# A change to a kernel

A Trainium2 kernel in Tile for eight cores. Each change is traced through the code before it is run; then its result is given, and at the end why.

## The inputs

From the reference program:

~~~python
D_MODEL = 1024
BATCH = 1
SEQ = 2048
DEPTH = 1
GRID_W = 64
CTX_LEN = 256
HEAD_DIM = 64
ATT_W = D_MODEL // 2
NA_HEADS = ATT_W // HEAD_DIM
NA_ROWS_MAX = 8
NA_COLS = 16
NA_QCOLS = 16
SG_W = D_MODEL // 4
SG_GROUPS = 4
SG_CHUNK = 128
CV_W = D_MODEL // 4
CV_GROUPS = 4
CV_KERNEL = 31
MIX_W = ATT_W + SG_W + CV_W
N_IN = 3 * ATT_W + 2 * SG_W + 2 * CV_W
D_FF = 256 * ((8 * D_MODEL // 3 + 255) // 256)
FFN_KERNEL = 3
EPS = 1e-6
NEG_INF = -1e30
kernel_name = "hybrid_natten_gmlp_conformer_dit"
_drawn_inputs = setup_float32
def setup_float32(seed: int = 0) -> dict:
    key = jax.random.key(0)
    ks = jax.random.split(key, 24)
    D = D_MODEL
    def n(k, shape, s):
        return jax.random.normal(k, shape, jnp.float32) * s
    return {
        "x": n(ks[0], (BATCH, SEQ, D), 1.0),
        "c": n(ks[1], (BATCH, D), 1.0),
        "ctx": n(ks[2], (BATCH, CTX_LEN, D), 1.0),
        "c_ctx": n(ks[3], (D,), 1.0),
        "ada_w": n(ks[4], (DEPTH, D, 6 * D), 0.5 * D ** -0.5),
        "ada_b": n(ks[5], (DEPTH, 6 * D), 0.02),
        "norm1_g": 1.0 + n(ks[6], (DEPTH, D), 0.05),
        "w_in": n(ks[7], (DEPTH, D, N_IN), D ** -0.5),
        "na_rpb": n(ks[8], (DEPTH, NA_HEADS, 2 * NA_ROWS_MAX - 1, 2 * NA_COLS - 1), 0.5),
        "sg_norm_g": 1.0 + n(ks[9], (DEPTH, SG_W), 0.05),
        "sg_norm_b": n(ks[10], (DEPTH, SG_W), 0.02),
        "sg_w": n(ks[11], (DEPTH, SG_GROUPS, SG_CHUNK, SG_CHUNK), SG_CHUNK ** -0.5),
        "sg_b": 1.0 + n(ks[12], (DEPTH, SG_GROUPS, SG_CHUNK), 0.1),
        "cv_w": n(ks[13], (DEPTH, CV_KERNEL, CV_W), CV_KERNEL ** -0.5),
        "cv_b": n(ks[14], (DEPTH, CV_W), 0.02),
        "cv_norm_g": 1.0 + n(ks[15], (DEPTH, CV_W), 0.05),
        "cv_norm_b": n(ks[16], (DEPTH, CV_W), 0.02),
        "w_out": n(ks[17], (DEPTH, MIX_W, D), MIX_W ** -0.5),
        "norm2_g": 1.0 + n(ks[18], (DEPTH, D), 0.05),
        "ffn_w_up": n(ks[19], (DEPTH, D, 2 * D_FF), D ** -0.5),
        "ffn_conv_w": n(ks[20], (DEPTH, FFN_KERNEL, D_FF), FFN_KERNEL ** -0.5),
        "ffn_conv_b": n(ks[21], (DEPTH, D_FF), 0.02),
        "ffn_w_down": n(ks[22], (DEPTH, D_FF, D), D_FF ** -0.5),
        "final_norm_g": 1.0 + n(ks[23], (D,), 0.05),
    }
def setup_float32(seed=0):
    import zlib
    import numpy as np
    out = dict(_drawn_inputs(seed))
    spreads = {}
    factors = {'ctx': 3.263,
     'norm1_g': 4.757,
     'na_rpb': 7.868,
     'sg_norm_g': 8.0,
     'sg_norm_b': 22.964,
     'sg_b': 5.053,
     'cv_b': 48.034,
     'cv_norm_g': 51.378,
     'cv_norm_b': 174.631,
     'norm2_g': 3.609,
     'ffn_conv_b': 26.999}
    for name, (base, spread) in spreads.items():
        noise = np.random.default_rng([zlib.crc32(name.encode()), seed]).standard_normal(out[name].shape)
        drawn = base * np.exp(spread * noise) if base else spread * noise
        out[name] = __import__('jax').numpy.asarray(drawn.astype(out[name].dtype))
    for name, factor in factors.items():
        out[name] = (out[name] * factor).astype(out[name].dtype)
    return out
def setup_inputs():
    return {k: jnp.asarray(v).astype(jnp.bfloat16) for k, v in setup_float32(0).items()}
~~~

## The kernel

This version passes the check below. Parts that the changes do not touch are left out, as marked.

~~~python
import contextlib
import numpy as np
import ml_dtypes
import concourse.bass as bass
import concourse.tile as tile
from concourse import mybir
from concourse.libnrt import (
    PhysicalAddress,
    get_dma_mask_from_physical,
    logical_to_physical_core_id,
)
F32 = mybir.dt.float32
BF = mybir.dt.bfloat16
ACT = mybir.ActivationFunctionType
ALU = mybir.AluOpType
AX = mybir.AxisListType
ALL = ("core_a", "core_b", "hbm")
NC8 = [list(range(8))]
HS = 664
def input_shard_spec():
    return {
        "ctx": (None, ALL, None),
    }
# ... lines 24 to 26 left out
        for rq in range(4):
# ... lines 28 to 36 left out
def _edge_table():
    e = np.ones((8, 128, 2), np.float32)
    e[0, :, 0] = 0.0
    e[7, :, 1] = 0.0
    return e
def _peer(arm, r):
    base = arm.logical - arm.logical % 8
    ph = logical_to_physical_core_id(base + r, arm.node_id_4, trn_type="TRN2")
    return PhysicalAddress.from_phys(ph, node_id=arm.node_id_4), get_dma_mask_from_physical(
        arm.pa.phys, ph
    )
def _pick(mask, n):
    es = [e for e in range(16) if mask >> e & 1][:n]
    assert len(es) == n, (hex(mask), n)
    return sum(1 << e for e in es)
def _two_masks(m1, m2):
    if bin(m1).count("1") <= bin(m2).count("1"):
        a = _pick(m1, 8)
        b = _pick(m2 & ~a, 8)
    else:
        b = _pick(m2, 8)
        a = _pick(m1 & ~b, 8)
    return a, b
def kernel(tc, ins, outs):
    nc = tc.nc
    sp, act, dve, pool, pe = nc.sync, nc.scalar, nc.vector, nc.gpsimd, nc.tensor
    out = outs[0]
    x2d = ins["x"][0]
    ENG = mybir.EngineType
    mask_d = nc.inline_tensor(_mask_table(), name="mask_tab")
    edge_d = nc.inline_tensor(_edge_table(), name="edge_tab")
    ident_d = nc.inline_tensor(np.eye(128).astype(ml_dtypes.bfloat16), name="ident_tab")
    tab_d = nc.dram_tensor("rpb_tab", [32 * (8 * HS + 1)], BF)
    outbuf = nc.dram_tensor("outbuf", [8, 256, 1024], BF)
    es = contextlib.ExitStack()
    with es:
        es.enter_context(tc.manual_schedule(engines={ENG.Pool, ENG.SP}))
        cp = es.enter_context(tc.sbuf_pool(name="const", bufs=1))
        AR = es.enter_context(tc.sbuf_pool(name="arena", bufs=1))
        tp = es.enter_context(tc.sbuf_pool(name="tmp", bufs=2))
        class Region:
            def __init__(self, base, size):
                self.cur, self.end = base, base + size
            def tile(self, shape, dt=BF, name="t"):
                n = int(np.prod(shape[1:])) * mybir.dt.size(dt)
                n = (n + 31) // 32 * 32
                off = self.cur
                self.cur += n
                assert self.cur <= self.end, (name, self.cur, self.end)
                return AR.tile(shape, dt, name=name, offset=off)
        def tmp(n=256, dt=F32):
            return tp.tile([128, 288], F32, tag="f", name="ftmp", bufs=7)[:, 0:n]
        K = 1024
        w_in = Region(0, 40 * K).tile([128, 8, 2560], BF, name="w_in")
        w_out = Region(40 * K, 16 * K).tile([128, 8, 1024], BF, name="w_out")
        diag = Region(64 * K, 16 * K).tile([128, 62, 128], BF, name="diag")
        ada2 = Region(80 * K, 8 * K).tile([128, 8, 512], BF, name="ada2")
        EA = Region(88 * K, 20 * K)
        A = Region(108 * K, 37 * K)
        mod_a1 = cp.tile([128, 8, 4], F32, name="mod_a1")
        mod_a2 = cp.tile([128, 8, 4], F32, name="mod_a2")
        kvc = cp.tile([128, 8, 8, 32], BF, name="kvc")
        kvprev = cp.tile([128, 2064], BF, name="kvprev")
        kvnext = cp.tile([128, 2064], BF, name="kvnext")
        eprev = cp.tile([128, 8], BF, name="eprev")
        enext = cp.tile([128, 8], BF, name="enext")
        cc = es.enter_context(
            tc.collective(
                replica_groups=NC8,
                shared_outs=[
                    mod_a1[:], mod_a2[:], kvc[:], kvprev[:], kvnext[:], eprev[:], enext[:],
                    outbuf[:, :, :],
# ... lines 109 to 112 left out
        s_m1, s_m2, s_kc, s_kv, s_e, s_o0, s_o1, s_o2 = cc.sems
        spid = sp.partition_id()
        rowsc = cp.tile([16, 128], BF, name="rowsc")
        rows0 = cp.tile([64, 128], BF, name="rows0")
        ident = cp.tile([128, 128], BF, name="ident")
# ... lines 118 to 120 left out
        xs = EA.tile([128, 2, 1024], BF, name="xs")
        xh = EA.tile([64, 1024], BF, name="xh")
        ada1 = EA.tile([128, 8, 256], BF, name="ada1")
        ada_src = ins["ada_w"][0].rearrange("(k p) c -> p k c", p=128)
        def load_x(j):
            sp.dma_start(out=xs[:, j, :], in_=x2d[bass.ds(spid * 256 + 128 * j, 128), :])
        def load_ada1(k):
            sp.dma_start(out=ada1[:, k : k + 4], in_=ada_src[:, k : k + 4, bass.ds(spid * 256, 256)])
# ... lines 129 to 132 left out
        sp.dma_start(out=xh[0:16], in_=x2d[bass.ds((spid * 256 + 2032) % 2048, 16), :])
        sp.dma_start(out=xh[16:32], in_=x2d[bass.ds((spid * 256 + 256) % 2048, 16), :])
        sp.dma_start(out=xh[32:64], in_=ins["ctx"][0])
        sp.dma_start(out=rows0[0:48], in_=ins["ada_b"][0].rearrange("(a b) -> a b", b=128))
        sp.dma_start(out=rows0[48:56], in_=ins["norm1_g"][0].rearrange("(a b) -> a b", b=128))
        sp.dma_start(out=rows0[56:64], in_=ins["norm2_g"][0].rearrange("(a b) -> a b", b=128))
        rows2 = cp.tile([62, 128], BF, name="rows2")
        sp.dma_start(out=rows2[:], in_=ins["cv_w"][0].rearrange("k (a b) -> (k a) b", b=128))
        tb = A.tile([8, HS], BF, name="tb")
# ... lines 142 to 145 left out
        win_src = ins["w_in"][0].rearrange("(k p) c -> p k c", p=128)
        def load_win(lo):
            for k in range(8):
                sp.dma_start(out=w_in[:, k, lo : lo + 512], in_=win_src[:, k, lo : lo + 512])
        load_win(512)
        load_win(1024)
        rows1 = cp.tile([102, 128], BF, name="rows1")
        sp.dma_start(out=rows1[0:2], in_=ins["cv_b"][0].rearrange("(a b) -> a b", b=128))
        sp.dma_start(out=rows1[2:4], in_=ins["cv_norm_g"][0].rearrange("(a b) -> a b", b=128))
        sp.dma_start(out=rows1[4:6], in_=ins["cv_norm_b"][0].rearrange("(a b) -> a b", b=128))
        sp.dma_start(out=rows1[6:28], in_=ins["ffn_conv_b"][0].rearrange("(a b) -> a b", b=128))
# ... lines 157 to 159 left out
        sp.dma_start(out=rows1[94:102], in_=ins["final_norm_g"][:].rearrange("(a b) -> a b", b=128))
        load_win(0)
        dve.tensor_scalar(out=tb[:], in0=tb[:], scalar1=-1.0, scalar2=None, op0=ALU.mult)
        sp.dma_start(
            out=bass.AP(tab_d, 0, [[HS, 8], [8 * HS + 1, 32], [1, HS]]),
            in_=tb[:].unsqueeze(1).broadcast_to([8, 32, HS]),
        )
        mask = A.tile([128, 2, 480], BF, name="mask")
        sp.dma_start(
            out=mask[:].rearrange("p a b -> p (a b)"),
            in_=mask_d[bass.ds(spid, 1), :, :].rearrange("o p c -> (o p) c"),
        )
        sgw = A.tile([128, 4, 128], BF, name="sgw")
        sp.dma_start(out=sgw[:], in_=ins["sg_w"][0].rearrange("g p q -> p g q"))
        load_win(1536)
        bias = A.tile([128, 8, 1216], BF, name="bias")
        def load_bias(half):
            for rq in range(4):
                off = 32 + (3 - rq) * 40 + (7 if half else 15)
                sp.dma_start(
                    out=bias[rq * 32 : rq * 32 + 32, :, half * 736 : half * 736 + 480],
                    in_=bass.AP(tab_d, off, [[8 * HS, 32], [HS, 8], [1, 480]]),
                )
        load_bias(0)
        sng = A.tile([128, 256], BF, name="sng")
        snb = A.tile([128, 256], BF, name="snb")
        sp.dma_start(out=sng[:], in_=ins["sg_norm_g"][0:1, :].partition_broadcast(128))
        sp.dma_start(out=snb[:], in_=ins["sg_norm_b"][0:1, :].partition_broadcast(128))
        edge = cp.tile([128, 2], F32, name="edge")
        sp.dma_start(out=edge[:], in_=edge_d[bass.ds(spid, 1), :, :].rearrange("o p c -> (o p) c"))
# ... lines 190 to 195 left out
        sgb = A.tile([128, 2, 128], BF, name="sgb")
# ... lines 197 to 207 left out
        def load_up(i):
            w = Region(up_off[i] * K, 8 * K).tile([128, 2, 8, 256], BF, name=f"w_up{i}")
            for s in (1, 0):
                for k in range(0, 8, 2):
                    sp.dma_start(
                        out=w[:, s, k : k + 2],
                        in_=up_src[:, k : k + 2, s * 2816 + i * 256 : s * 2816 + i * 256 + 256],
                    )
            w_up[i] = w
        load_up(0)
        eps = cp.tile([128, 1], F32, name="eps")
        dve.memset(eps[:], 1e-6)
        junk = cp.tile([128, 1], F32, name="junk")
        act.activation(junk[:], eps[:], ACT.Tanh)
        ones = cp.tile([128, 128], BF, name="ones")
        dve.memset(ones[:], 1.0)
        bd = cp.tile([128, 128], BF, name="bd")
# ... lines 225 to 227 left out
        nhalf = cp.tile([128, 1], F32, name="nhalf")
        dve.memset(nhalf[:], -0.5)
        onesf = cp.tile([128, 128], F32, name="onesf")
        dve.memset(onesf[:], 1.0)
        bd2 = cp.tile([128, 2], BF, name="bd2")
# ... lines 233 to 235 left out
        ss = cp.tile([128, 3], F32, name="ss")
# ... lines 237 to 239 left out
        def mm_tile(shape, dt=F32, name="mm"):
            return ps.tile(shape, dt, tag="a", name=name, bufs=8)
        colsc = cp.tile([128, 16], F32, name="colsc")
# ... lines 243 to 245 left out
        th = cp.tile([128, 16], F32, name="th")
# ... lines 247 to 250 left out
        cs = cp.tile([128, 8, 2], BF, name="cs")
# ... lines 252 to 263 left out
        mm1 = cp.tile([128, 4], F32, name="mm1")
        dve.tensor_copy(out=mm1[:], in_=pm[:])
        identf = cp.tile([128, 128], F32, name="identf")
        dve.tensor_copy(out=identf[:], in_=ident[:])
        xsq = EA.tile([128, 1024], BF, name="xsq")
        xsq2 = EA.tile([128, 1024], BF, name="xsq2")
# ... lines 270 to 278 left out
        rs1 = cp.tile([128, 3], F32, name="rs1")
        qz = cp.tile([128, 8, 256], BF, name="qz")
        pool.memset(qz[:], 0.0)
        inc = cc.remote_dma_broadcast_einops(
            mod_a1[:], mm1[:], remote_sem=s_m1, repeat="R p c -> S p R c"
        )
        cc.wait_inc(s_m1, inc, acquire=[mod_a1[:]])
        pool.tensor_tensor(out=rs1[:], in0=ss[:], in1=nhalf[:].broadcast_to([128, 3]), op=ALU.pow)
        pool.memset(bias[:, :, 480:736], 0.0)
        xT = cp.tile([128, 8, 320], BF, name="xT")
# ... lines 289 to 311 left out
        RSb = EA.tile([128, 320], BF, name="RSb")
        act.copy(RSb[:], prs[:])
        xnT = EA.tile([128, 8, 320], BF, name="xnT")
# ... lines 315 to 319 left out
        cols0 = cp.tile([128, 64], F32, name="cols0")
        p0 = mm_tile([128, 64], BF)
        pe.transpose(p0[:], rows0[:], ident[0:64, 0:64])
        dve.tensor_copy(out=cols0[:], in_=p0[:])
        mod1 = cp.tile([128, 16, 2], F32, name="mod1")
        dve.tensor_tensor(
            out=mod1[:], in0=mod_a1[:].rearrange("p r (i s) -> p (r i) s", s=2),
            in1=cols0[:, 0:16].unsqueeze(2).broadcast_to([128, 16, 2]), op=ALU.add,
        )
        A1 = cp.tile([128, 8, 2], F32, name="A1")
# ... lines 330 to 334 left out
        hT = A.tile([128, 8, 320], BF, name="hT")
        for k in range(8):
# ... lines 337 to 345 left out
            else:
# ... lines 347 to 349 left out
                )
        def winmm(p, col, lo, hi):
            for k in range(8):
                pe.matmul(
                    p, lhsT=w_in[:, k, col : col + 128], rhs=hT[:, k, lo:hi],
                    start=(k == 0), stop=(k == 7),
                )
        kvc_m = A.tile([128, 8, 32], BF, name="kvc_m")
# ... lines 358 to 361 left out
        inc = cc.remote_dma_broadcast_einops(
            kvc[:], kvc_m[:], remote_sem=s_kc, repeat="R p t c -> S p t R c"
        )
        cc.wait_inc(s_kc, inc, acquire=[kvc[:]])
        kvown = cp.tile([128, 2064], BF, name="kvown")
        dve.memset(kvown[:, 1024:2064], 1.0)
        def kof(t_):
            return t_[:, 0:1024].rearrange("p (t c) -> p t c", t=4)
        def vof(t_):
            return t_[:, 1024:2064].rearrange("p (j f) -> p j f", j=2)
# ... lines 372 to 389 left out
        def neighbours(sem, src_to_prev, dst_at_prev, src_to_next, dst_at_next):
            for arm in tc.SwitchCoreId([ENG.Pool], n=256):
                r = arm.logical % 8
                pp, m1 = _peer(arm, (r + 7) % 8)
                pn, m2 = _peer(arm, (r + 1) % 8)
                a, b = _two_masks(m1, m2)
                cc.remote_dma_fused(
                    [
                        bass.RemoteDMATransfer(
                            dma_engine_mask=a, srcs=[src_to_prev],
                            dsts=[bass.Dst(dst_at_prev, rid=pp.rid, pnc=pp.pnc, write_sem=sem.sem)],
                        ),
                        bass.RemoteDMATransfer(
                            dma_engine_mask=b, srcs=[src_to_next],
                            dsts=[bass.Dst(dst_at_next, rid=pn.rid, pnc=pn.pnc, write_sem=sem.sem)],
                        ),
                    ]
                )
        EB = Region(88 * K, 20 * K)
        PTs = [EB.tile([128, 8, 128], BF, name=f"PT{i}") for i in range(3)]
        Pb = []
        for half in range(2):
            for b in range(2):
                pb = EB.tile([128, 1024], BF, name=f"P{half}{b}")
                pool.memset(pb[:], 0.0)
                Pb.append(pb)
        neighbours(s_kv, kvown[:], kvnext[:], kvown[:], kvprev[:])
        cc.wait_inc(s_kv, 16, acquire=[kvprev[:], kvnext[:]])
        cols2 = cp.tile([128, 62], F32, name="cols2")
        p2 = mm_tile([128, 62], BF)
        pe.transpose(p2[:], rows2[:], ident[0:62, 0:62])
        dve.tensor_scalar(out=cols2[:], in0=p2[:], scalar1=0.5, scalar2=None, op0=ALU.mult)
        for i in range(62):
            dve.tensor_scalar(
                out=diag[:, i, :], in0=ident[:], scalar1=cols2[:, i : i + 1], scalar2=None,
                op0=ALU.mult,
            )
        for t in range(4):
            p = mm_tile([128, 256])
            winmm(p[:], t * 128, 0, 256)
            pq = p[:].rearrange("p (r a c) -> p a r c", a=2, c=32)
            qv = qz[:].rearrange("p h (a r c) -> p h a r c", a=2, c=32)
# ... lines 432 to 436 left out
        vc = cp.tile([128, 2, 520], BF, name="vc")
        dve.memset(vc[:], 1.0)
        kc_v = kvc[:].rearrange("p t r c -> p t (r c)")
        uT = A.tile([128, 2, 256], BF, name="uT")
# ... lines 441 to 444 left out
        vn = A.tile([128, 2, 256], BF, name="vn")
        for j in range(2):
# ... lines 447 to 454 left out
            st = tp.tile([128, 6], F32, name="st", bufs=2)
            dve.bn_stats(st[:], gv)
            ag = tp.tile([128, 2], F32, name="ag", bufs=2)
# ... lines 458 to 461 left out
            rv = tp.tile([128, 1], F32, name="rv", bufs=2)
            pool.tensor_tensor(out=rv[:], in0=ag[:, 1:2], in1=nhalf[:], op=ALU.pow)
            gb = tp.tile([128, 256], BF, name="gb", bufs=2)
# ... lines 465 to 478 left out
        for half in range(2):
# ... lines 480 to 486 left out
        cols1 = cp.tile([128, 102], F32, name="cols1")
# ... lines 488 to 490 left out
        wsT = A.tile([128, 4, 128], BF, name="wsT")
        p3 = mm_tile([128, 4, 128], BF)
        for g in range(4):
            pe.transpose(p3[:, g, :], sgw[:, g, :], ident[:])
        dve.tensor_copy(out=wsT[:], in_=p3[:])
        p1.close()
        p2x = es.enter_context(contextlib.ExitStack())
        ps2 = p2x.enter_context(tc.psum_pool(name="ps2", bufs=1, reuse_waits="tile"))
        mixT = cp.tile([128, 8, 256], BF, name="mixT")
        vs = [(vof(kvprev), 0), (vof(kvprev), 1), (vof(kvown), 0), (vof(kvown), 1),
              (vof(kvnext), 0), (vof(kvnext), 1), (vc, 0), (vc, 1)]
        oqs = {}
        def fill_tile(shape, dt=F32, name="fl"):
            return ps2.tile(shape, dt, tag="a", name=name, bufs=2)
        st_ = {}
        def unit_a(n):
# ... lines 507 to 510 left out
            S = ps2.tile([128, 1024], F32, tag="S", name="S", bufs=2)
# ... lines 512 to 519 left out
            mn = tp.tile([128, 1], F32, name="mn", bufs=4)
# ... lines 521 to 525 left out
            P = Pb[half * 2 + h % 2]
# ... lines 527 to 533 left out
        def unit_b(n):
            P = st_.pop(n)
            pT = ps2.tile([128, 8, 128], BF, tag="pT", name="pT", bufs=1)
            for i in range(8):
                pe.transpose(pT[:, i, :], P[:, i * 128 : i * 128 + 128], ident[:])
            PT = PTs[n % 3]
            if n % 8 in (2, 5, 7):
                act.copy(PT[:], pT[:])
            else:
                dve.tensor_copy(out=PT[:], in_=pT[:])
            st_[n] = PT
        def unit_c(n):
            half, h = n // 8, n % 8
            if h % 4 == 0:
                st_["oq"] = ps2.tile([128, 4, 65], F32, tag="oq", name="oq", bufs=1)
            oq = st_["oq"]
            PT = st_.pop(n)
# ... lines 551 to 556 left out
            if h % 4 == 3:
                att = tp.tile([128, 4, 64], BF, name="att", bufs=2)
                rc = tp.tile([128, 4], F32, name="rc", bufs=2)
# ... lines 560 to 580 left out
        hc = A.tile([128, 2, 288], BF, name="hc")
        yc = EB.tile([128, 2, 256], F32, name="yc")
        ycb = EB.tile([128, 2, 256], BF, name="ycb")
        fs = {}
        def f_gate(t):
            pg = fill_tile([128, 288])
            winmm(pg[:], 2304 + t * 128, 0, 288)
            sg_ = tmp(288)
            act.activation(sg_, pg[:], ACT.Tanh, scale=0.5)
            fs["sg"] = sg_
        def f_a(t):
            pa = fill_tile([128, 288])
            winmm(pa[:], 2048 + t * 128, 0, 288)
            sg_ = fs["sg"]
            for lo, hi, o in ((0, 256, 16), (256, 272, 0), (272, 288, 272)):
                dve.scalar_tensor_tensor(
                    out=hc[:, t, o : o + hi - lo], in0=sg_[:, lo:hi], scalar=1.0, in1=pa[:, lo:hi],
                    op0=ALU.add, op1=ALU.mult,
                )
            pool.tensor_scalar(
                out=hc[:, t, 0:16], in0=hc[:, t, 0:16], scalar1=edge[:, 0:1], scalar2=None,
                op0=ALU.mult,
            )
            pool.tensor_scalar(
                out=hc[:, t, 272:288], in0=hc[:, t, 272:288], scalar1=edge[:, 1:2], scalar2=None,
                op0=ALU.mult,
            )
        def f_conv(t, part):
            if part == 0:
                fs["cv"] = fill_tile([128, 256])
            p = fs["cv"]
            for i in range(part * 8, min(31, part * 8 + 8)):
                pe.matmul(
                    p[:], lhsT=diag[:, 2 * i + t, :], rhs=hc[:, t, 1 + i : 257 + i],
                    start=(i == 0), stop=(i == 30),
                )
            if part == 3:
                act.activation(yc[:, t, :], p[:], ACT.Identity, bias=cols1[:, t : t + 1])
                dve.tensor_copy(out=ycb[:, t, :], in_=yc[:, t, :])
        def f_mod2():
            pm2 = fill_tile([128, 4])
            for i in range(4):
                for k in range(8):
                    pe.matmul(
                        pm2[:, i : i + 1], lhsT=ada2[:, k, i * 128 : (i + 1) * 128],
                        rhs=cs[:, k, 0:1], start=(k == 0), stop=(k == 7),
                    )
            mm2 = cp.tile([128, 4], F32, name="mm2")
            dve.tensor_copy(out=mm2[:], in_=pm2[:])
            inc = cc.remote_dma_broadcast_einops(
                mod_a2[:], mm2[:], remote_sem=s_m2, repeat="R p c -> S p R c"
            )
            cc.wait_inc(s_m2, inc, acquire=[mod_a2[:]])
        def f_sgu(t):
            p = fill_tile([128, 2, 128])
            for j in range(2):
                for g in range(2):
                    pe.matmul(
                        p[g * 64 : g * 64 + 64, j, :],
                        lhsT=vn[:, j, (2 * t + g) * 64 : (2 * t + g) * 64 + 64],
                        rhs=wsT[:, 2 * t + g, :], start=True, stop=True,
                    )
            mx = tmp()
            dve.tensor_tensor(
                out=mx.rearrange("p (a b) -> p a b", a=2), in0=p[:],
                in1=sgb[:, t, :].unsqueeze(1).broadcast_to([128, 2, 128]), op=ALU.add,
            )
            pool.tensor_tensor(out=mixT[:, 4 + t, :], in0=mx, in1=uT[:, t, :], op=ALU.mult)
        def f_gln1():
            p = fill_tile([128, 2, 256])
            for t in range(2):
                pe.matmul(p[:, t, :], lhsT=bd[:], rhs=ycb[:, t, :], start=True, stop=True)
            dve.tensor_tensor(out=yc[:], in0=yc[:], in1=p[:], op=ALU.subtract)
            act.activation(ycb[:], yc[:], ACT.Square)
        def f_gln2():
            p = fill_tile([128, 4, 2])
            for t in range(2):
                for j in range(2):
                    pe.matmul(
                        p[:, 2 * t + j, :], lhsT=ycb[:, t, j * 128 : j * 128 + 128], rhs=bd2[:],
                        start=True, stop=True,
                    )
            vr = cp.tile([128, 8], F32, name="vr")
            dve.tensor_scalar(
                out=vr[:], in0=p[:].rearrange("p a b -> p (a b)"), scalar1=1e-6, scalar2=None,
                op0=ALU.add,
            )
            pool.tensor_tensor(out=vr[:], in0=vr[:], in1=nhalf[:].broadcast_to([128, 8]), op=ALU.pow)
            rsx = A.tile([128, 8, 64], BF, name="rsx")
            pool.tensor_copy(out=rsx[:], in_=vr[:].unsqueeze(2).broadcast_to([128, 8, 64]))
            fs["rsx"] = rsx[:].rearrange("p (a g) e -> p a (g e)", g=2)
        def f_gln3():
            p = fill_tile([128, 4, 128])
            for a in range(4):
                pe.matmul(p[:, a, :], lhsT=fs["rsx"][:, a, :], rhs=ident[:], start=True, stop=True)
            dve.tensor_tensor(
                out=yc[:].rearrange("p t c -> p (t c)"), in0=yc[:].rearrange("p t c -> p (t c)"),
                in1=p[:].rearrange("p a c -> p (a c)"), op=ALU.mult,
            )
            for t in range(2):
                pool.tensor_scalar(
                    out=yc[:, t, :], in0=yc[:, t, :], scalar1=cvh[:, t : 1 + t],
                    scalar2=cvh[:, 2 + t : 3 + t], op0=ALU.mult, op1=ALU.add,
                )
            tt = A.tile([128, 2, 256], BF, name="tt")
            act.activation(tt[:], yc[:], ACT.Tanh)
            dve.scalar_tensor_tensor(
                out=mixT[:, 6:8, :], in0=tt[:], scalar=1.0, in1=yc[:], op0=ALU.add, op1=ALU.mult
            )
        Breg = Region(88 * K, 57 * K)
        mod2 = cp.tile([128, 32], F32, name="mod2")
        A2 = cp.tile([128, 8], F32, name="A2")
        x1T = Region(145 * K, 8 * K).tile([128, 8, 256], F32, name="x1T")
        sq2 = Region(153 * K, 4 * K).tile([128, 8, 256], BF, name="sq2")
        cvh = cp.tile([128, 4], F32, name="cvh")
        dve.tensor_scalar(out=cvh[:], in0=cols1[:, 2:6], scalar1=0.5, scalar2=None, op0=ALU.mult)
        def f_mod2b():
            dve.tensor_tensor(
                out=mod2[:], in0=mod_a2[:].rearrange("p r c -> p (r c)"), in1=cols0[:, 16:48],
                op=ALU.add,
            )
            dve.scalar_tensor_tensor(
                out=A2[:], in0=mod2[:, 16:24], scalar=1.0, in1=cols0[:, 56:64], op0=ALU.add,
                op1=ALU.mult,
            )
        def hv(ap, half):
            return ap.rearrange("p (r a c) -> p a r c", a=2, c=32)[:, half]
        def hc_(ap):
            return ap.rearrange("p (r c) -> p r c", c=32)
        def wout(half, t, alloc):
            p = alloc([128, 128], name="W")
            for n, k in enumerate((4, 5, 6, 7, 0, 1, 2, 3)):
                pe.matmul(
                    p[:], lhsT=w_out[:, k, t * 128 : t * 128 + 128], rhs=hv(mixT[:, k, :], half),
                    start=(n == 0), stop=(n == 7),
                )
            dve.scalar_tensor_tensor(
                out=hv(x1T[:, t, :], half), in0=hc_(p[:]), scalar=mod2[:, t : t + 1],
                in1=hv(xT[:, t, 0:256], half), op0=ALU.mult, op1=ALU.add,
            )
            act.activation(
                hc_(sq2[:, t, half * 128 : half * 128 + 128]), hv(x1T[:, t, :], half), ACT.Square
            )
        fill = [
            lambda: f_gate(0), lambda: f_a(0), lambda: f_gate(1), lambda: f_a(1),
            lambda: f_conv(0, 0), lambda: f_conv(0, 1), lambda: f_conv(0, 2), lambda: f_conv(0, 3),
            lambda: f_mod2(),
            lambda: f_conv(1, 0), lambda: f_conv(1, 1), lambda: f_conv(1, 2), lambda: f_conv(1, 3),
            lambda: f_sgu(0), lambda: f_gln1(), lambda: f_sgu(1), lambda: f_gln2(),
            lambda: None, lambda: f_mod2b(), lambda: None, lambda: f_gln3(), lambda: None,
        ] + [lambda t=t: wout(0, t, fill_tile) for t in range(8)]
        fill = iter(fill)
        def nf():
            g = next(fill, None)
            if g is not None:
                g()
        unit_a(0)
# ... lines 738 to 751 left out
        act.activation(junk[:], eps[:], ACT.Silu)
        for i in range(1, 9):
            load_up(i)
        h2 = Breg.tile([128, 8, 258], BF, name="h2")
        hff = Breg.tile([128, 22, 256], BF, name="hff")
        dn_src = ins["ffn_w_down"][0].rearrange("(f p) c -> p f c", p=128)
        w_dn = {}
        def load_dn(i, reg):
            w = reg.tile([128, 2, 1024], BF, name=f"w_dn{i}")
            for f in range(2):
                sp.dma_start(out=w[:, f, :], in_=dn_src[:, 2 * i + f, :])
            w_dn[i] = w
        for i in range(10):
            load_dn(i, Breg)
        p3x = es.enter_context(contextlib.ExitStack())
        ps3 = p3x.enter_context(tc.psum_pool(name="ps3", bufs=8, reuse_waits="tile"))
        def pb_tile(shape, dt=F32, name="pb"):
            return ps3.tile(shape, dt, tag="a", name=name, bufs=8)
        def norm2(half):
            p = pb_tile([128, 1], name="N2")
            for t in range(8):
                pe.matmul(
                    p[:], lhsT=sq2[:, t, half * 128 : half * 128 + 128], rhs=ones[:, 0:1],
                    start=(t == 0), stop=(t == 7),
                )
            v2 = tp.tile([128, 1], F32, name="v2", bufs=2)
            dve.tensor_scalar(
                out=v2[:], in0=p[:], scalar1=1.0 / 1024, scalar2=1e-6, op0=ALU.mult, op1=ALU.add
            )
            pool.tensor_tensor(out=v2[:], in0=v2[:], in1=nhalf[:], op=ALU.pow)
            dg = tmp(128)
            dve.tensor_scalar(out=dg, in0=identf[:], scalar1=v2[:], scalar2=None, op0=ALU.mult)
            rs2 = pb_tile([128, 128], name="R2")
            pe.matmul(rs2[:], lhsT=onesf[:], rhs=dg, start=True, stop=True)
            for t in range(8):
                ht = tmp(128)
                dve.scalar_tensor_tensor(
                    out=hc_(ht), in0=hv(x1T[:, t, :], half), scalar=A2[:, t : t + 1],
                    in1=hc_(rs2[:]), op0=ALU.mult, op1=ALU.mult,
                )
                act.activation(
                    hv(h2[:, t, 1:257], half), hc_(ht), ACT.Identity, bias=mod2[:, 8 + t : 9 + t]
                )
        NU = 6
        Us = {}
        def up_half(half):
            for f in range(NU):
                if f % 2 == 0 and half == 0:
                    Us[f // 2] = pb_tile([128, 2, 256], name="U2")
                p = Us[f // 2]
                for k in range(8):
                    pe.matmul(
                        hv(p[:, f % 2, :], half),
                        lhsT=w_up[f // 2][:, 1, k, (f % 2) * 128 : (f % 2) * 128 + 128],
                        rhs=hv(h2[:, k, 1:257], half), start=(k == 0), stop=(k == 7),
                    )
        for t in range(8):
            wout(1, t, pb_tile)
        norm2(0)
        norm2(1)
        esrc = cp.tile([128, 2, 8], BF, name="esrc")
        dve.tensor_copy(out=esrc[:, 0, :], in_=h2[:, :, 1])
        dve.tensor_copy(out=esrc[:, 1, :], in_=h2[:, :, 256])
        neighbours(s_e, esrc[:, 0, :], enext[:], esrc[:, 1, :], eprev[:])
        cc.wait_inc(s_e, 16, acquire=[eprev[:], enext[:]])
        for i in range(9, 11):
            load_up(i)
# ... lines 819 to 827 left out
        for f in range(22):
            w = w_up[f // 2]
            cw = (f % 2) * 128
            if f < NU:
                U = Us[f // 2][:, f % 2, :]
            else:
                Ut = pb_tile([128, 256], name="U")
                U = Ut[:]
# ... lines 836 to 840 left out
            G = pb_tile([128, 258], name="G")
# ... lines 842 to 851 left out
            for kk in (1, 2):
                dve.scalar_tensor_tensor(
                    out=t0, in0=G[:, kk : kk + 256],
                    scalar=cols1[:, 28 + 22 * kk + f : 29 + 22 * kk + f], in1=t0, op0=ALU.mult,
                    op1=ALU.add,
                )
            s0 = tmp()
            act.activation(s0, t0, ACT.Silu)
            dve.tensor_tensor(out=hff[:, f, :], in0=U, in1=s0, op=ALU.mult)
        act.activation(junk[:], eps[:], ACT.Sqrt)
        RS = Region(153 * K, 4 * K)
        so = [s_o0, s_o1, s_o2]
        for q, (o, n) in enumerate(((0, 128), (128, 64), (192, 64))):
            pss = pb_tile([128, 1], name="pss")
            pt = pb_tile([128, 1024], BF, name="ptr")
            Ds = {}
            def down(t, lo, hi):
                if lo == 0:
                    Ds[t] = pb_tile([128, 128], name="D")
                for f in range(lo, hi):
                    pe.matmul(
                        Ds[t][:, 0:n], lhsT=w_dn[f // 2][:, f % 2, t * 128 : t * 128 + 128],
                        rhs=hff[:, f, o : o + n], start=(f == 0), stop=(f == 21),
                    )
            def post_a(t):
# ... lines 877 to 881 left out
                sqo = tp.tile([128, 128], BF, name="sqo", bufs=3)
                act.activation(sqo[:, 0:n], x2, ACT.Square)
                xg = tp.tile([128, 128], BF, name="xg", bufs=3)
# ... lines 885 to 889 left out
            def post_b(t):
                sqo, xg = Ds.pop(t)
                pe.transpose(pt[0:n, t * 128 : t * 128 + 128], xg[:, 0:n], ident[:])
                pe.matmul(
                    pss[0:n, :], lhsT=sqo[:, 0:n], rhs=ones[:, 0:1], start=(t == 0), stop=(t == 7)
                )
# ... lines 896 to 904 left out
            rso = tp.tile([128, 1], F32, name="rso", bufs=2)
            act.activation(rso[0:n], pss[0:n], ACT.Sqrt, bias=eps[0:n], scale=1.0 / 1024)
            dve.reciprocal(rso[0:n], rso[0:n])
            ob = RS.tile([128, 1024], BF, name="ob") if q < 2 else Region(4 * K, 2 * K).tile([128, 1024], BF, name="ob2")
# ... lines 909 to 912 left out
            for arm in tc.SwitchCoreId([ENG.Pool], n=256):
                r = arm.logical % 8
                if r == 0:
                    tot = 0
                    for s in range(1, 8):
                        tot += bin(_peer(arm, s)[1]).count("1")
                    cc.wait_inc(so[q], tot, acquire=[outbuf[1:8, o : o + n, :]])
                else:
                    pa_, m = _peer(arm, 0)
# ... lines 922 to 941 left out
~~~

## The check

Each version is built for the chip and then run in the instruction-level simulator with its race detector on. The run must end, and the outputs must be finite and agree with the reference within bounds. A version can fail by a data race, a semaphore race, a deadlock, NaN or inf, wrong values, a read of memory that it has not written, or a refusal by the build. The simulator fills memory that was never written with NaN and refuses most reads of bytes that still belong to an earlier tile. Tile gives a tile its slot at its first write; tiles of one tag take their slots in the order in which the code first writes them, while other ready work may be reordered; a deadlock over slots is found when the kernel is built. The race detector takes semaphore waits and drains, with what follows from them, as order. Queue order serves between TensorE's matmuls and transposes, except in the row-tile case below; on another engine it does not order a compute instruction's write after an earlier compute instruction's read, whatever the distance. It also counts as data races, when nothing orders them, two engines on one PSUM bank and 32-partition quadrant, reads included; two matmuls from different row tiles of one tiling mode into one bank and quadrant; and two Pool instructions in which different Q7 cores both read or both write the same 16 partitions, the cores being counted from each operand's start partition. A wait on an engine's compute instruction covers its earlier compute instructions. Most reads of SBUF or PSUM bytes last written under another tensor's name are refused, padding included.

## Change 1, to the kernel above

~~~diff
--- before.py
+++ after.py
@@ -85,7 +85,7 @@
                 assert self.cur <= self.end, (name, self.cur, self.end)
                 return AR.tile(shape, dt, name=name, offset=off)
         def tmp(n=256, dt=F32):
-            return tp.tile([128, 288], F32, tag="f", name="ftmp", bufs=7)[:, 0:n]
+            return tp.tile([128, 288], F32, tag="f", name="ftmp", bufs=6)[:, 0:n]
         K = 1024
         w_in = Region(0, 40 * K).tile([128, 8, 2560], BF, name="w_in")
         w_out = Region(40 * K, 16 * K).tile([128, 8, 1024], BF, name="w_out")
@@ -148,7 +148,28 @@
             for k in range(8):
                 sp.dma_start(out=w_in[:, k, lo : lo + 512], in_=win_src[:, k, lo : lo + 512])
         load_win(512)
+        dve.tensor_scalar(out=tb[:], in0=tb[:], scalar1=-1.0, scalar2=None, op0=ALU.mult)
+        sp.dma_start(
+            out=bass.AP(tab_d, 0, [[HS, 8], [8 * HS + 1, 32], [1, HS]]),
+            in_=tb[:].unsqueeze(1).broadcast_to([8, 32, HS]),
+        )
         load_win(1024)
+        mask = A.tile([128, 2, 480], BF, name="mask")
+        sp.dma_start(
+            out=mask[:].rearrange("p a b -> p (a b)"),
+            in_=mask_d[bass.ds(spid, 1), :, :].rearrange("o p c -> (o p) c"),
+        )
+        bias = A.tile([128, 8, 1216], BF, name="bias")
+        def load_bias(half):
+            for rq in range(4):
+                off = 32 + (3 - rq) * 40 + (7 if half else 15)
+                sp.dma_start(
+                    out=bias[rq * 32 : rq * 32 + 32, :, half * 736 : half * 736 + 480],
+                    in_=bass.AP(tab_d, off, [[8 * HS, 32], [HS, 8], [1, 480]]),
+                )
+        load_bias(0)
+        load_win(0)
+        load_win(1536)
         rows1 = cp.tile([102, 128], BF, name="rows1")
         sp.dma_start(out=rows1[0:2], in_=ins["cv_b"][0].rearrange("(a b) -> a b", b=128))
         sp.dma_start(out=rows1[2:4], in_=ins["cv_norm_g"][0].rearrange("(a b) -> a b", b=128))
@@ -158,29 +179,8 @@
             out=rows1[28:94], in_=ins["ffn_conv_w"][0].rearrange("k (a b) -> (k a) b", b=128)
         )
         sp.dma_start(out=rows1[94:102], in_=ins["final_norm_g"][:].rearrange("(a b) -> a b", b=128))
-        load_win(0)
-        dve.tensor_scalar(out=tb[:], in0=tb[:], scalar1=-1.0, scalar2=None, op0=ALU.mult)
-        sp.dma_start(
-            out=bass.AP(tab_d, 0, [[HS, 8], [8 * HS + 1, 32], [1, HS]]),
-            in_=tb[:].unsqueeze(1).broadcast_to([8, 32, HS]),
-        )
-        mask = A.tile([128, 2, 480], BF, name="mask")
-        sp.dma_start(
-            out=mask[:].rearrange("p a b -> p (a b)"),
-            in_=mask_d[bass.ds(spid, 1), :, :].rearrange("o p c -> (o p) c"),
-        )
         sgw = A.tile([128, 4, 128], BF, name="sgw")
         sp.dma_start(out=sgw[:], in_=ins["sg_w"][0].rearrange("g p q -> p g q"))
-        load_win(1536)
-        bias = A.tile([128, 8, 1216], BF, name="bias")
-        def load_bias(half):
-            for rq in range(4):
-                off = 32 + (3 - rq) * 40 + (7 if half else 15)
-                sp.dma_start(
-                    out=bias[rq * 32 : rq * 32 + 32, :, half * 736 : half * 736 + 480],
-                    in_=bass.AP(tab_d, off, [[8 * HS, 32], [HS, 8], [1, 480]]),
-                )
-        load_bias(0)
         sng = A.tile([128, 256], BF, name="sng")
         snb = A.tile([128, 256], BF, name="snb")
         sp.dma_start(out=sng[:], in_=ins["sg_norm_g"][0:1, :].partition_broadcast(128))
@@ -321,6 +321,10 @@
         p0 = mm_tile([128, 64], BF)
         pe.transpose(p0[:], rows0[:], ident[0:64, 0:64])
         dve.tensor_copy(out=cols0[:], in_=p0[:])
+        cols2 = cp.tile([128, 62], F32, name="cols2")
+        p2 = mm_tile([128, 62], BF)
+        pe.transpose(p2[:], rows2[:], ident[0:62, 0:62])
+        dve.tensor_scalar(out=cols2[:], in0=p2[:], scalar1=0.5, scalar2=None, op0=ALU.mult)
         mod1 = cp.tile([128, 16, 2], F32, name="mod1")
         dve.tensor_tensor(
             out=mod1[:], in0=mod_a1[:].rearrange("p r (i s) -> p (r i) s", s=2),
@@ -387,6 +391,11 @@
             i_ = p[:].rearrange("p (h e) -> p h e", e=64)
             dve.tensor_copy(out=o_[:, 0:4, 0:64], in_=i_[:, 0:4])
             act.copy(o_[:, 4:8, 0:64], i_[:, 4:8])
+        for i in range(62):
+            dve.tensor_scalar(
+                out=diag[:, i, :], in0=ident[:], scalar1=cols2[:, i : i + 1], scalar2=None,
+                op0=ALU.mult,
+            )
         def neighbours(sem, src_to_prev, dst_at_prev, src_to_next, dst_at_next):
             for arm in tc.SwitchCoreId([ENG.Pool], n=256):
                 r = arm.logical % 8
@@ -415,15 +424,6 @@
                 Pb.append(pb)
         neighbours(s_kv, kvown[:], kvnext[:], kvown[:], kvprev[:])
         cc.wait_inc(s_kv, 16, acquire=[kvprev[:], kvnext[:]])
-        cols2 = cp.tile([128, 62], F32, name="cols2")
-        p2 = mm_tile([128, 62], BF)
-        pe.transpose(p2[:], rows2[:], ident[0:62, 0:62])
-        dve.tensor_scalar(out=cols2[:], in0=p2[:], scalar1=0.5, scalar2=None, op0=ALU.mult)
-        for i in range(62):
-            dve.tensor_scalar(
-                out=diag[:, i, :], in0=ident[:], scalar1=cols2[:, i : i + 1], scalar2=None,
-                op0=ALU.mult,
-            )
         for t in range(4):
             p = mm_tile([128, 256])
             winmm(p[:], t * 128, 0, 256)
@@ -493,6 +493,49 @@
         for g in range(4):
             pe.transpose(p3[:, g, :], sgw[:, g, :], ident[:])
         dve.tensor_copy(out=wsT[:], in_=p3[:])
+        hc = A.tile([128, 2, 288], BF, name="hc")
+        fs = {}
+        def f_gate(t):
+            pg = mm_tile([128, 288])
+            winmm(pg[:], 2304 + t * 128, 0, 288)
+            sg_ = tmp(288)
+            act.activation(sg_, pg[:], ACT.Tanh, scale=0.5)
+            fs["sg"] = sg_
+        def f_a(t):
+            pa = mm_tile([128, 288])
+            winmm(pa[:], 2048 + t * 128, 0, 288)
+            sg_ = fs["sg"]
+            for lo, hi, o in ((0, 256, 16), (256, 272, 0), (272, 288, 272)):
+                dve.scalar_tensor_tensor(
+                    out=hc[:, t, o : o + hi - lo], in0=sg_[:, lo:hi], scalar=1.0, in1=pa[:, lo:hi],
+                    op0=ALU.add, op1=ALU.mult,
+                )
+            pool.tensor_scalar(
+                out=hc[:, t, 0:16], in0=hc[:, t, 0:16], scalar1=edge[:, 0:1], scalar2=None,
+                op0=ALU.mult,
+            )
+            pool.tensor_scalar(
+                out=hc[:, t, 272:288], in0=hc[:, t, 272:288], scalar1=edge[:, 1:2], scalar2=None,
+                op0=ALU.mult,
+            )
+        def f_mod2():
+            pm2 = mm_tile([128, 4])
+            for i in range(4):
+                for k in range(8):
+                    pe.matmul(
+                        pm2[:, i : i + 1], lhsT=ada2[:, k, i * 128 : (i + 1) * 128],
+                        rhs=cs[:, k, 0:1], start=(k == 0), stop=(k == 7),
+                    )
+            mm2 = cp.tile([128, 4], F32, name="mm2")
+            dve.tensor_copy(out=mm2[:], in_=pm2[:])
+            inc = cc.remote_dma_broadcast_einops(
+                mod_a2[:], mm2[:], remote_sem=s_m2, repeat="R p c -> S p R c"
+            )
+            cc.wait_inc(s_m2, inc, acquire=[mod_a2[:]])
+        for t in range(2):
+            f_gate(t)
+            f_a(t)
+        f_mod2()
         p1.close()
         p2x = es.enter_context(contextlib.ExitStack())
         ps2 = p2x.enter_context(tc.psum_pool(name="ps2", bufs=1, reuse_waits="tile"))
@@ -578,33 +621,8 @@
                 ],
                 pA[:].rearrange("p t (r c) -> p t r c", c=32),
             )
-        hc = A.tile([128, 2, 288], BF, name="hc")
         yc = EB.tile([128, 2, 256], F32, name="yc")
         ycb = EB.tile([128, 2, 256], BF, name="ycb")
-        fs = {}
-        def f_gate(t):
-            pg = fill_tile([128, 288])
-            winmm(pg[:], 2304 + t * 128, 0, 288)
-            sg_ = tmp(288)
-            act.activation(sg_, pg[:], ACT.Tanh, scale=0.5)
-            fs["sg"] = sg_
-        def f_a(t):
-            pa = fill_tile([128, 288])
-            winmm(pa[:], 2048 + t * 128, 0, 288)
-            sg_ = fs["sg"]
-            for lo, hi, o in ((0, 256, 16), (256, 272, 0), (272, 288, 272)):
-                dve.scalar_tensor_tensor(
-                    out=hc[:, t, o : o + hi - lo], in0=sg_[:, lo:hi], scalar=1.0, in1=pa[:, lo:hi],
-                    op0=ALU.add, op1=ALU.mult,
-                )
-            pool.tensor_scalar(
-                out=hc[:, t, 0:16], in0=hc[:, t, 0:16], scalar1=edge[:, 0:1], scalar2=None,
-                op0=ALU.mult,
-            )
-            pool.tensor_scalar(
-                out=hc[:, t, 272:288], in0=hc[:, t, 272:288], scalar1=edge[:, 1:2], scalar2=None,
-                op0=ALU.mult,
-            )
         def f_conv(t, part):
             if part == 0:
                 fs["cv"] = fill_tile([128, 256])
@@ -617,20 +635,6 @@
             if part == 3:
                 act.activation(yc[:, t, :], p[:], ACT.Identity, bias=cols1[:, t : t + 1])
                 dve.tensor_copy(out=ycb[:, t, :], in_=yc[:, t, :])
-        def f_mod2():
-            pm2 = fill_tile([128, 4])
-            for i in range(4):
-                for k in range(8):
-                    pe.matmul(
-                        pm2[:, i : i + 1], lhsT=ada2[:, k, i * 128 : (i + 1) * 128],
-                        rhs=cs[:, k, 0:1], start=(k == 0), stop=(k == 7),
-                    )
-            mm2 = cp.tile([128, 4], F32, name="mm2")
-            dve.tensor_copy(out=mm2[:], in_=pm2[:])
-            inc = cc.remote_dma_broadcast_einops(
-                mod_a2[:], mm2[:], remote_sem=s_m2, repeat="R p c -> S p R c"
-            )
-            cc.wait_inc(s_m2, inc, acquire=[mod_a2[:]])
         def f_sgu(t):
             p = fill_tile([128, 2, 128])
             for j in range(2):
@@ -721,14 +725,44 @@
             act.activation(
                 hc_(sq2[:, t, half * 128 : half * 128 + 128]), hv(x1T[:, t, :], half), ACT.Square
             )
+        h2 = Region(157 * K, 5 * K).tile([128, 8, 258], BF, name="h2")
+        def norm2_a(half, alloc):
+            p = alloc([128, 1], name="N2")
+            for t in range(8):
+                pe.matmul(
+                    p[:], lhsT=sq2[:, t, half * 128 : half * 128 + 128], rhs=ones[:, 0:1],
+                    start=(t == 0), stop=(t == 7),
+                )
+            v2 = tp.tile([128, 1], F32, name="v2", bufs=2)
+            dve.tensor_scalar(
+                out=v2[:], in0=p[:], scalar1=1.0 / 1024, scalar2=1e-6, op0=ALU.mult, op1=ALU.add
+            )
+            pool.tensor_tensor(out=v2[:], in0=v2[:], in1=nhalf[:], op=ALU.pow)
+            fs["v2"] = v2
+        def norm2_b(half, alloc):
+            dg = tmp(128)
+            dve.tensor_scalar(out=dg, in0=identf[:], scalar1=fs["v2"][:], scalar2=None, op0=ALU.mult)
+            rs2 = alloc([128, 128], name="R2")
+            pe.matmul(rs2[:], lhsT=onesf[:], rhs=dg, start=True, stop=True)
+            for t in range(8):
+                ht = tmp(128)
+                dve.scalar_tensor_tensor(
+                    out=hc_(ht), in0=hv(x1T[:, t, :], half), scalar=A2[:, t : t + 1],
+                    in1=hc_(rs2[:]), op0=ALU.mult, op1=ALU.mult,
+                )
+                act.activation(
+                    hv(h2[:, t, 1:257], half), hc_(ht), ACT.Identity, bias=mod2[:, 8 + t : 9 + t]
+                )
         fill = [
-            lambda: f_gate(0), lambda: f_a(0), lambda: f_gate(1), lambda: f_a(1),
             lambda: f_conv(0, 0), lambda: f_conv(0, 1), lambda: f_conv(0, 2), lambda: f_conv(0, 3),
-            lambda: f_mod2(),
+            lambda: f_sgu(0),
             lambda: f_conv(1, 0), lambda: f_conv(1, 1), lambda: f_conv(1, 2), lambda: f_conv(1, 3),
-            lambda: f_sgu(0), lambda: f_gln1(), lambda: f_sgu(1), lambda: f_gln2(),
-            lambda: None, lambda: f_mod2b(), lambda: None, lambda: f_gln3(), lambda: None,
-        ] + [lambda t=t: wout(0, t, fill_tile) for t in range(8)]
+            lambda: f_sgu(1), lambda: f_gln1(), lambda: f_mod2b(), lambda: f_gln2(),
+            lambda: None, lambda: None, lambda: f_gln3(), lambda: None, lambda: None,
+        ] + [lambda t=t: wout(0, t, fill_tile) for t in range(8)] + [
+            lambda: None, lambda: norm2_a(0, fill_tile), lambda: None,
+            lambda: norm2_b(0, fill_tile),
+        ]
         fill = iter(fill)
         def nf():
             g = next(fill, None)
@@ -749,10 +783,9 @@
         for g in fill:
             g()
         p2x.close()
-        act.activation(junk[:], eps[:], ACT.Silu)
+        act.activation(junk[:], sq2[:, 7, 128:129], ACT.Silu)
         for i in range(1, 9):
             load_up(i)
-        h2 = Breg.tile([128, 8, 258], BF, name="h2")
         hff = Breg.tile([128, 22, 256], BF, name="hff")
         dn_src = ins["ffn_w_down"][0].rearrange("(f p) c -> p f c", p=128)
         w_dn = {}
@@ -767,31 +800,6 @@
         ps3 = p3x.enter_context(tc.psum_pool(name="ps3", bufs=8, reuse_waits="tile"))
         def pb_tile(shape, dt=F32, name="pb"):
             return ps3.tile(shape, dt, tag="a", name=name, bufs=8)
-        def norm2(half):
-            p = pb_tile([128, 1], name="N2")
-            for t in range(8):
-                pe.matmul(
-                    p[:], lhsT=sq2[:, t, half * 128 : half * 128 + 128], rhs=ones[:, 0:1],
-                    start=(t == 0), stop=(t == 7),
-                )
-            v2 = tp.tile([128, 1], F32, name="v2", bufs=2)
-            dve.tensor_scalar(
-                out=v2[:], in0=p[:], scalar1=1.0 / 1024, scalar2=1e-6, op0=ALU.mult, op1=ALU.add
-            )
-            pool.tensor_tensor(out=v2[:], in0=v2[:], in1=nhalf[:], op=ALU.pow)
-            dg = tmp(128)
-            dve.tensor_scalar(out=dg, in0=identf[:], scalar1=v2[:], scalar2=None, op0=ALU.mult)
-            rs2 = pb_tile([128, 128], name="R2")
-            pe.matmul(rs2[:], lhsT=onesf[:], rhs=dg, start=True, stop=True)
-            for t in range(8):
-                ht = tmp(128)
-                dve.scalar_tensor_tensor(
-                    out=hc_(ht), in0=hv(x1T[:, t, :], half), scalar=A2[:, t : t + 1],
-                    in1=hc_(rs2[:]), op0=ALU.mult, op1=ALU.mult,
-                )
-                act.activation(
-                    hv(h2[:, t, 1:257], half), hc_(ht), ACT.Identity, bias=mod2[:, 8 + t : 9 + t]
-                )
         NU = 6
         Us = {}
         def up_half(half):
@@ -807,8 +815,8 @@
                     )
         for t in range(8):
             wout(1, t, pb_tile)
-        norm2(0)
-        norm2(1)
+        norm2_a(1, pb_tile)
+        norm2_b(1, pb_tile)
         esrc = cp.tile([128, 2, 8], BF, name="esrc")
         dve.tensor_copy(out=esrc[:, 0, :], in_=h2[:, :, 1])
         dve.tensor_copy(out=esrc[:, 1, :], in_=h2[:, :, 256])
@@ -858,7 +866,8 @@
             s0 = tmp()
             act.activation(s0, t0, ACT.Silu)
             dve.tensor_tensor(out=hff[:, f, :], in0=U, in1=s0, op=ALU.mult)
-        act.activation(junk[:], eps[:], ACT.Sqrt)
+        act.activation(junk[:], hff[:, 21, 0:1], ACT.Square)
+        act.activation(junk[:], junk[:], ACT.Sqrt)
         RS = Region(153 * K, 4 * K)
         so = [s_o0, s_o1, s_o2]
         for q, (o, n) in enumerate(((0, 128), (128, 64), (192, 64))):
~~~

### Trace

1. The diff, in order.
- `tmp`: tag "f" goes from 7 to 6 slots of 1152 bytes.
- SP queue: the `tb` negation, the `tab_d` write, `mask`, `bias` and `load_bias(0)` move earlier, and `load_win(0)` and `load_win(1536)` follow them. The order of `mask`, `bias` and `sgw` in region `A` changes.
- `cols2`/`p2` move up beside `cols0`. The `diag` loop moves before `neighbours`.
- `hc`, `f_gate`, `f_a` and `f_mod2` run before `p1.close()`, on `mm_tile` (tag "a", 8 banks). Semaphore `s_m2` is used earlier.
- `h2` goes to byte 157K, outside `Breg`. `norm2` splits into `norm2_a` and `norm2_b`, with half 0 in the fill list on `fill_tile`.
- The fill list is reordered.
- The `Silu` preload reads `sq2[:, 7, 128:129]` instead of `eps`.
- The `Sqrt` preload now follows a `Square` of `hff[:, 21, 0:1]` into `junk`.

2. Space. `h2` takes 8·258·2 = 4128 bytes, so the arena ends at 160768 + 4128 = 164896. The printed `cp` tiles, each rounded to 32 bytes, add up to about 36832: the largest are `kvc` 4096, three kv tiles of 4128, `qz` 4096, `xT` 5120, `mixT` 4096 and `vc` 2080. The printed `tp` tiles are 6·1152 = 6912 plus 4096 for the rest. The sum is 212736, against 224 − 16 = 208 KiB = 212992 in the Trainium skill's SBUF page. That is narrowly under; seven slots would be over. Left-out lines could declare more, so this is narrow but not a shown refusal.

3. Region sums. `Breg` now holds `hff` 11264 and ten `w_dn` of 4096, 52224 of 58368. Region `A` holds the same tiles in another order, so its total is unchanged.

4. Does `load_bias(0)` read `tab_d` early? The write `out=bass.AP(tab_d, 0, ...)` still stands before it on SP. The Trainium skill's DMA page says that queue order does not order a read after a write, so the semaphore is what counts. Tile derives that wait from the write and read of `tab_d`, and SP's wait depends only on the `tb` load and the DVE negation, neither of which needs a later SP instruction. The bounds for the last element are 167 + 480 = 647 < 664. Closed.

5. `cols2`: `rows2` is loaded by SP before `tb`; `p2` is one bank, freed by the `cols2` write. `diag[:, i, :]` for i = 0, 30, 61 uses `cols2[:, i : i + 1]`, which is written in full before the loop. Nothing else printed occupies 64K to 80K at that time.

6. Early gate. `f_gate(0)` writes a [128, 288] fp32 bank, 1152 bytes, under one bank. `winmm` reads `w_in` columns 2304 and 2048 onward; the load of 2048:2560 is in left-out lines. `f_a` covers `hc` columns 16:272, 0:16 and 272:288, all 288, before the two Pool scalings. These touch the same partitions on the same cores and disjoint columns. `sg_` has its last reader in `f_a(t)`, so the loop holds at most two `tmp` slots. Closed as far as printed.

7. `f_mod2`: `mm2` is written from four accumulation columns in one bank, each finished (`stop` at k = 7) before the next column's `start`, so no partial sum is lost. The broadcast uses `s_m2` once and waits `inc` on Pool with `acquire=[mod_a2[:]]`. Every core reaches this point after the `s_kv` wait, and nothing before it needs the result. `f_mod2b` is later in the fill list. Closed.

8. Fill order. `f_conv(0, 3)` and `f_conv(1, 3)` write `yc` and `ycb` before `f_gln1`; `f_sgu(1)` comes between the last conv part and `f_gln1`, with its own bank. `fs["cv"]` holds one of the two `fill_tile` slots, and `f_sgu(0)` comes after `f_conv(0, 3)` has read it out. `f_mod2b` precedes all `wout` and `norm2_b` calls, so `mod2` and `A2` exist. Closed.

9. `norm2_a(0, fill_tile)`: it reads `sq2[:, t, 0:128]` for t = 0 to 7, the columns that `wout(0, t, ...)` writes, and all eight calls stand before it. `norm2_b(0)` writes `hv(h2[:, t, 1:257], 0)`; half 1 is written by `norm2_b(1, pb_tile)` after `wout(1, t, pb_tile)`. `esrc` reads columns 1 (half 0) and 256 (half 1) after both. Closed.

10. `tmp` at six slots: `norm2_b` holds `dg` to the `rs2` matmul and each `ht` to its activation, so slots free in program order. The FFN loop has `s0` and a `t0` in left-out lines. No printed chain holds six at once.

11. `act.activation(junk[:], sq2[:, 7, 128:129], ACT.Silu)`: who wrote that element? The only printed writer is `hc_(sq2[:, t, half * 128 : half * 128 + 128])` in `wout`. With half = 0 and t = 7 it writes columns 0:128, the last being 127. Column 128 is the first of half = 1. The fill list calls only `wout(0, t, fill_tile)`. The call `wout(1, t, pb_tile)` stands after `p2x.close()`, after this activation, after the loads and after `ps3` is opened.

12. Could scheduling put the writer first? Tile builds the dependence from code order: the read is traced first, so the later `Square` into columns 128:256 becomes a write after the read and must follow it. Could older bytes be there? The tile `sq2` owns 153K to 157K; no earlier printed tile reaches that range, and bytes under another name would be refused as well. The left-out lines before `for g in fill:` drive the units, and the half 1 calls appear in full below. So the read meets memory that nothing has written, in all 128 partitions.

13. `hff[:, 21, 0:1]` is written by the loop's last trip, f = 21, before `Square` reads it; `Sqrt` then reads a written, non-negative `junk`. This preload closes.

14. Weighing. The unwritten read in step 11 is certain on every schedule and precedes everything in the FFN. The narrow margin is only a possible refusal at build. `junk` feeds no output, so an output NaN is less likely than the read itself being reported. The forecast is a read of never-written `sq2` bytes by the `Silu` preload.

Verdict before the run: it reads memory that it has not written, or goes out of bounds (chance of passing: 5 in 100).

### Result

The version read memory that it had not written, or went out of bounds.

~~~text
concourse.bass_interp.WorkerFailure: Worker process crashed during simulation: 1 (exit code 1), 2 (exit code 1), 3 (exit code 1), 4 (exit code 1), 5 (exit code 1), 6 (exit code 1), 7 (exit code 1), 8 (exit code 1)
Worker 1 raised RuntimeError: Attempt to read data for sbuf tensor sq2_1095 (id: 96) accessed memory that's uninitialized
(The other workers' errors are in this exception's `raised`, and on stderr.)
~~~

## Trying a fix

Step 11 found this fault. The message's `sq2_1095` is the `sq2` that `act.activation(junk[:], sq2[:, 7, 128:129], ACT.Silu)` reads: column 128 is half 1, while only columns 0:128 are written. Column 127 is the last of half 0 and keeps the preload behind `wout(0, 7, fill_tile)`.

~~~diff
--- before.py
+++ after.py
@@ -784,5 +784,5 @@
             g()
         p2x.close()
-        act.activation(junk[:], sq2[:, 7, 128:129], ACT.Silu)
+        act.activation(junk[:], sq2[:, 7, 127:128], ACT.Silu)
         for i in range(1, 9):
             load_up(i)
~~~

Column 127 of `sq2[:, 7, :]` is written in all 128 partitions by the `Square` of `wout(0, 7, fill_tile)`, which the fill list issues before the preload. The read adds no tile or byte, and the build that ran already held the space total. The later preload reads `hff[:, 21, 0:1]`, which the last FFN trip wrote. The remaining risk is a second fault in the moved `h2` or the FFN, which the early stop hid. Chance of passing: 88 in 100.

The patched version passed the check.

The pass confirms that the preload's operand was the fault and that nothing hidden behind it fails this check; the patched version was not run on a chip. The patch cures the fault: the byte read now has an earlier writer, the half 0 `Square`. The preload stays where it stood before and after change 1, and gives up only a data tie to half 1, which that place could not supply. The printed code shows no other place to mend.

## Why change 1 failed

The rule is the check's own: most reads of memory that nothing has written are refused, this activation's among them, and Tile takes the dependence from code order, so a writer that stands later cannot serve the read. Before change 1 the operand of this preload was `eps`, set by `dve.memset(eps[:], 1e-6)`.

On a chip the value would go only to `junk`, whose next printed use, `act.activation(junk[:], hff[:, 21, 0:1], ACT.Square)`, overwrites it. By the code only the checker objects (not run on a chip).

The trace in hindsight. Step 11 decided it. Step 7 is false where it says Pool waits: "waits `inc` on Pool". Here `cc.wait_inc` without `block_collective=True` executes nothing and holds no engine; this core's later accesses of `mod_a2` wait for the count. "after the `s_kv` wait" in the same step names a hold that does not exist either.

The sums of steps 2 and 3 recount exactly: 212736 against about 208 KiB, and 52224 of 58368. The run reached simulation, so the build did not refuse that margin; the patched version keeps the same printed tiles. Steps 5 and 12 lean on `up_off`, which is left out, for the bytes that `load_up(0)` takes, and step 6 on the unprinted load of `w_in` columns 2048:2560.

To carry over. When a table-preload activation is given a data operand to pin its position, check that the exact columns it reads are written by an instruction earlier in the code, not by the other half of a loop that comes later.
